# A change to a kernel

A Trainium2 kernel in raw Bass. Each change is traced through the code before it is run; then its result is given, and at the end why.

## The inputs

From the reference program:

~~~python
D_MODEL = 1024
BATCH = 1
SEQ = 256
DEPTH = 1
HEAD_DIM = 64
N_MOBA_HEADS = 6
N_DIFF_HEADS = 6
N_SB_HEADS = 6
DIFF_QK_DIM = HEAD_DIM // 2
MOBA_BLOCK = 256
MOBA_TOPK = 3
MOBA_Q_CHUNK = 64
Q_BLOCK = 128
D_FF = 2816
N_BRANCH = 3
LN_EPS = 1e-5
SUBLN_EPS = 1e-5
MOBA_W = N_MOBA_HEADS * HEAD_DIM
DIFF_QK_W = N_DIFF_HEADS * 2 * DIFF_QK_DIM
DIFF_V_W = N_DIFF_HEADS * HEAD_DIM
SB_W = N_SB_HEADS * HEAD_DIM
IN_SIZES = (MOBA_W, MOBA_W, MOBA_W, DIFF_QK_W, DIFF_QK_W, DIFF_V_W, SB_W, SB_W, SB_W, N_BRANCH * D_MODEL)
N_IN = 3 * MOBA_W + 2 * DIFF_QK_W + DIFF_V_W + 3 * SB_W + N_BRANCH * D_MODEL
F32 = jnp.float32
DEPTH_2 = 2
N_A_LAYERS = DEPTH_2 // 2
N_B_LAYERS = DEPTH_2 - N_A_LAYERS
CONV_WIDTH = 3
N_HEADS = 16
HEAD_DIM_2 = D_MODEL // N_HEADS
N_KV_GROUPS = 4
HEADS_PER_GROUP = N_HEADS // N_KV_GROUPS
CMP_BLOCK = 32
CMP_STRIDE = 16
CMP_HIDDEN = 4 * HEAD_DIM_2
SEL_BLOCK = 64
N_SELECT = 16
WINDOW = 512
N_KV_SLOTS = 6
QUERY_CHUNK = 32
EPS = 1e-6
def setup_inputs(seed=0):
    out = dict(first_inputs(seed))
    for name, value in second_inputs(seed + 1).items():
        if name != "x":
            out[name + "_2"] = value
    return out
def setup_inputs(seed=0):
    import zlib
    import numpy as np
    out = dict(_drawn_inputs(seed))
    spreads = {}
    factors = {'b_gate': 8.0,
     'diff_lambda': 3.325,
     'diff_subln_g': 8.0,
     'ffn_norm_2': 3.505,
     'kv_norm_2': 8.0,
     'cmp_pos_2': 2.876,
     'cmp_b1_2': 41.066,
     'k_norm_2': 8.0,
     'q_norm_2': 8.0}
    for name, (base, spread) in spreads.items():
        noise = np.random.default_rng([zlib.crc32(name.encode()), seed]).standard_normal(out[name].shape)
        drawn = base * np.exp(spread * noise) if base else spread * noise
        out[name] = __import__('jax').numpy.asarray(drawn.astype(out[name].dtype))
    for name, factor in factors.items():
        out[name] = (out[name] * factor).astype(out[name].dtype)
    return out
~~~

## The kernel

This version passes the check below. Parts that the changes do not touch are left out, as marked.

~~~python
from contextlib import ExitStack
import concourse.bass as bass
from concourse import mybir
F32 = mybir.dt.float32
F32R = mybir.dt.float32r
BF16 = mybir.dt.bfloat16
ALU = mybir.AluOpType
ACT = mybir.ActivationFunctionType
AX = mybir.AxisListType
P = 128
D = 1024
KC = D // P
S = 256
NT = S // P
# ... lines 15 to 21 left out
HD = 64
BW = 384
BC = BW // P
# ... lines 25 to 33 left out
GROUPS = 4
PER_GROUP = 4
# ... lines 36 to 45 left out
def two_block_kernel(nc, t, out):
# ... lines 47 to 50 left out
    with ExitStack() as ctx:
        def sb(name, shape, dt=F32):
            return ctx.enter_context(nc.sbuf_tensor(name, shape, dt))
        def sem(name):
            return ctx.enter_context(nc.semaphore(name))
# ... lines 56 to 62 left out
        z_sb = sb("z_sb", [P, NT, D])
# ... lines 64 to 72 left out
        causal = sb("causal", [P, P], BF16)
# ... lines 74 to 76 left out
        ident_b = sb("ident_b", [P, P], BF16)
        cols = sb("cols", [P, 80])
        bank = [ctx.enter_context(nc.psum_tensor(f"bank{i}", [P, 512], F32)) for i in range(8)]
        Y = [[bank[2], bank[3]], [bank[6], bank[7]]]
# ... lines 81 to 96 left out
        k_sel = sb("k_sel", [P, 2, S])
        k_win = sb("k_win", [P, 2, S])
        v_sel = sb("v_sel", [P, NT, S])
        v_win = sb("v_win", [P, NT, S])
# ... lines 101 to 103 left out
        v_cmp = sb("v_cmp", [P, GROUPS, PER_GROUP * HD])
        xc_hi, xc_lo, hid_row, cmp_w2, hid, hid_v, key_sq, key_ms, cmp_bias, kc_sq, kc_ms = layer_memory([
# ... lines 106 to 108 left out
            ("hid_v", [P, 2, GROUPS, PER_GROUP, 32], F32),
# ... lines 110 to 113 left out
        wg, wg_hi, wg_lo, branch_gate, q_ms, qT, sel_p, sel_pT, cmp_p, cmp_pT, cmp_mask, cmp_valid, cmp_row, sel_max, sel_sum, \
            sel_coef, sel_add = layer_memory([
                ("wg", [P, KC, 3 * NQ], F32), ("wg_hi", [P, KC, 3 * NQ], F32R), ("wg_lo", [P, KC, 3 * NQ], F32R),
                ("branch_gate", [P, NT, 3 * NQ], F32), ("q_ms", [P, 2, 2, NQ], F32),
                ("qT", [P, 2, PER_GROUP, S], F32),
# ... lines 119 to 121 left out
                ("sel_max", [P, 2, 8], F32), ("sel_sum", [P, 2, NT, PER_GROUP], F32), ("sel_coef", [P, 2, NT, PER_GROUP], F32),
                ("sel_add", [P, 512], F32)])
        q_n = sel_pT[:].rearrange("p a b c -> p (a b c)")[:, 0:NT * D].rearrange("p (t n c) -> p t n c", t=NT, n=2)
        gate_rows = sel_add[0:3 * NQ, 0:S]
        cmp_l = sel_add[:].rearrange("p (t h n) -> p t h n", t=NT, h=NQ)
# ... lines 127 to 216 left out
        cmp_masks = sem("cmp_masks")
        cmp_scored = sem("cmp_scored")
        cmp_shifted = sem("cmp_shifted")
        cmp_exped = sem("cmp_exped")
        cmp_weighted = sem("cmp_weighted")
        cmpT_psum = sem("cmpT_psum")
# ... lines 223 to 228 stand in the diff
        selT_psum = sem("selT_psum")
        selT_act = sem("selT_act")
        selT_dve = sem("selT_dve")
        sel_out = sem("sel_out")
        attended = sem("attended")
        consts = sem("consts")
# ... lines 235 to 274 left out
        def operand(n):
            return x_sb if n in (0, 1, 2) else z_sb
# ... lines 277 to 287 left out
        def normed_at(n, tt, which=None):
# ... lines 289 to 294 left out
        QKV = {"q, k of moba": ([(0, 256), (256, 256)], 4, 0), "k of moba, q of diff": ([(512, 256), (1152, 256)], 4, 4),
# ... lines 296 to 299 left out
        TILES = [("v of moba, sb",), ("v of diff",), ("q, k of moba",), ("k of moba, q of diff",), ("q, k of diff",),
                 ("gate", MOBA, 0), ("gate", MOBA, 1), ("q, k of sb",), ("branch", MOBA, 0), ("branch", MOBA, 1),
                 ("k, v of sb",), ("gate", DIFF, 0), ("gate", DIFF, 1), ("branch", DIFF, 0), ("branch", DIFF, 1),
                 ("gate", STICK, 0), ("gate", STICK, 1), ("branch", STICK, 0), ("branch", STICK, 1)]
        MIX_SLABS = [(i, kh) for i, what in enumerate(TILES[:16]) for kh in range(1 if what[0] == "branch" else 2)]
# ... lines 305 to 315 left out
        def ends(d):
            tile, kh = MIX_SLABS[d]
            return tile if kh == 1 or TILES[tile][0] == "branch" else None
        def branch_slab(b, half):
            return MIX_SLABS.index((TILES.index(("branch", b, half)), 0))
        def before(u):
            return u if u // HEADS == DIFF or u == 2 * HEADS else u - 1
        ROWS_A, ROWS_B = slice(0, P), slice(P, 3 * P)
        def tokens_of(x):
            return x[:, :, 0:16 * CMP_ROWS].rearrange("p a (g t) -> p a g t", t=S)
        def hidden_of(kv, hb):
            return bank[6 + kv][:, CMP_HID + hb * CMP_ROWS:CMP_HID + (hb + 1) * CMP_ROWS]
        UNITS = 2 * GROUPS
        Q_IN = [[0, 1], [6, 7]]
        Q_T = [[1, 2], [6, 7]]
        SCORES = [[3, 4, 5], [0, 1, 2]]
# ... lines 332 to 337 stand in the diff
            both = t["ffn_w_gate_up_2"][(f - 2) // 2, (f - 2) % 2]
            return both[:, 0:FF], both[:, FF:2 * FF], t["ffn_w_down_2"][(f - 2) // 2, (f - 2) % 2]
        def half_rows(w, kh):
            return w[kh * 512:(kh + 1) * 512, :].rearrange("(k p) n -> p k n", p=P)
        def inputs_before(n):
            return n + sum(k in (MIXER, NSA) for k in phases[:n])
        def width_of(k):
            n = max(m for m in range(len(phases)) if first_slab[m] <= k)
            d = k - first_slab[n]
            narrow = phases[n] == MIXER and d < len(MIX_SLABS) and TILES[MIX_SLABS[d][0]][0] in ("v of diff", "branch")
# ... lines 348 to 350 left out
        def _(sp):
# ... lines 352 to 382 left out
            for n, kind in enumerate(phases):
                s0 = first_slab[n]
                if kind == FFN:
                    gate, up, down = ffn_weights(ffn_number[n])
                    def gate_up(j, kh):
                        def pieces(slot):
                            dst = raw[:, slot, :].rearrange("p (k n) -> p k n", k=4)
                            at = slice(256 * j, 256 * (j + 1))
                            return [(dst[:, :, 0:256], half_rows(gate, kh)[:, :, at]),
# ... lines 392 to 396 left out
                    if n == 0:
                        for at, src in ((CONV_W, t["conv_w_2"][0].rearrange("w (k p) -> (w k) p", p=P)),
                                        (POS, t["cmp_pos_2"].rearrange("a (c q) d -> (a c) (q d)", q=2)),
                                        (CMP_B, t["cmp_b1_2"].rearrange("a (b p) -> (a b) p", p=P))):
                            sp.dma_start(z_sb[at:at + src.shape[0], 0, 0:P], src).then_inc(loaded_rows, 16)
                        for at, src in ((Q_NORM, t["q_norm_2"]), (K_NORM, t["k_norm_2"]), (SUBLN, t["diff_subln_g"])):
                            for twice in range(2):
                                sp.dma_start(z_sb[at:at + src.shape[0], 0, twice * HD:(twice + 1) * HD], src).then_inc(loaded_rows, 16)
                        sp.dma_start(z_sb[:, 1, 0:P], t["diff_lambda"][0].rearrange("a d -> (a d)").partition_broadcast(P)).then_inc(loaded_lam, 16)
# ... lines 406 to 411 left out
                elif kind == MIXER:
                    w = t["w_in"][0]
                    for d, (tile, kh) in enumerate(MIX_SLABS):
# ... lines 415 to 419 left out
                        if what[0] == "gate":
                            c0 = GATE0 + what[1] * D + what[2] * 512
                            load(s0 + d, columns(w, kh, [(c0, 256), (c0 + 256, 256)]))
                        elif what[0] == "branch":
# ... lines 424 to 445 left out
                elif kind == KV:
                    w = t["kv_w_2"]
                    for d, (pair, kh) in enumerate(((1, 0), (1, 1), (2, 0), (0, 0), (0, 1), (2, 1))):
                        load(s0 + d, columns(w, kh, [(512 * pair, 256), (512 * pair + 256, 256)]))
# ... lines 450 to 475 left out
        def _(pool):
# ... lines 477 to 481 left out
            pool.tensor_copy(ident_b[:], ident[:]).then_inc(consts, 1)
# ... lines 483 to 489 left out
            for m, first in ((near, 1), (causal, 0)):
                step(pool.memset(m[:], 0.0))
                step(pool.affine_select(out=m[:], in_=m[:], compare_op=ALU.is_ge, fill=MASKED, base=-first,
# ... lines 493 to 500 left out
            for n, kind in enumerate(phases):
# ... lines 502 to 511 left out
                if kind == NSA:
# ... lines 513 to 521 left out
                    for j in range(2):
                        for tt in range(NT):
                            pool.wait_ge(q_spread, NT * j + tt + 1)
                            at = slice(8 * tt, 8 * (tt + 1))
# ... lines 526 to 543 left out
        def _(act):
# ... lines 545 to 579 left out
            for n, kind in enumerate(phases):
                s0 = first_slab[n]
                if kind == MIXER:
                    def tile_out(tile):
                        what = TILES[tile]
                        if what[0] in QKV:
                            _, blocks, first = QKV[what[0]]
# ... lines 587 to 758 left out
                if kind == NSA:
                    act.wait_ge(loaded_wg, 16)
                    nc.scalar.activation(wg_hi[:], wg[:], ACT.Copy).then_inc(wg_high, 1)
                    def squares(j, tt):
# ... lines 763 to 766 left out
                        nc.scalar.activation(z_sb[:, tt, 512 * j:512 * (j + 1)], bank[Q_IN[j][tt]][:], ACT.Square).then_inc(q_squared, 1)
# ... lines 768 to 774 left out
                    def exponentials(w):
                        act.wait_ge(sel_neg, w + 1)
                        if w >= 2:
                            act.wait_ge(selT_psum, w - 1)
                            act.wait_ge(sel_weighed, w - 1)
# ... lines 780 to 795 left out
                    nc.scalar.activation(branch_gate[:], branch_gate[:], ACT.Exp, scale=-1.0).then_inc(gates_exped, 1)
# ... lines 797 to 861 left out
        def _(dve):
# ... lines 863 to 901 left out
            def layer_norm(n, tt, factor):
# ... lines 903 to 907 left out
                nc.vector.tensor_scalar(stats[:, 4 * tt + 2:4 * tt + 3], stats[:, 4 * tt + 1:4 * tt + 2], LN_EPS / factor ** 2, None,
                                        ALU.add).then_inc(spread, 1)
            def layer_norm_apply(n, tt):
# ... lines 911 to 916 left out
                nc.vector.scalar_tensor_tensor(out=xt, in0=xt, scalar=rstd, in1=gain[:, 1, :],
                                               op0=ALU.mult, op1=ALU.add).then_inc(normed, 1)
            def rms_norm(n, tt):
                dve.wait_ge(squared, NT * rms_uses[n] + tt + 1)
                nc.vector.tensor_scalar(stats[:, 10 + 2 * tt:11 + 2 * tt], stats[:, 8 + tt:9 + tt], 1.0 / D, RMS_EPS,
                                        ALU.mult, ALU.add).then_inc(spread, 1)
# ... lines 923 to 947 left out
            def small_parameters():
# ... lines 949 to 952 left out
                nc.vector.tensor_reduce(lam_col[:, 0:2], dots, AX.X, ALU.add).then_inc(lam_dots, 1)
# ... lines 954 to 958 left out
            for n, kind in enumerate(phases):
                s0 = first_slab[n]
                if kind == MIXER:
                    def tile_out(tile):
# ... lines 963 to 974 left out
                        elif what[0] == "gate":
# ... lines 976 to 981 left out
                            for tt in range(NT):
                                nc.vector.tensor_tensor(gates[:, tt, at], src[tt][:], b_gate[:, b, at], ALU.add).then_inc(gate_sum, 1)
                            dve.wait_ge(gate_sum, 4 * b + 2 * half + 2)
                            nc.vector.engine_nop().then_inc(pair_read[tile % 2], 2)
                        elif what[0] == "branch":
# ... lines 987 to 989 left out
                            for tt in range(NT):
# ... lines 991 to 994 left out
                                else:
                                    dve.wait_ge(merged, 4 * b)
                                    step(nc.vector.tensor_tensor(gates[:, tt, at], gates[:, tt, at], src[tt][:], ALU.mult))
                                    nc.vector.tensor_tensor(y, y, gates[:, tt, at], ALU.add).then_inc(merged, 1)
# ... lines 999 to 1021 left out
                    def weights_of(u):
# ... lines 1023 to 1043 left out
                        if b == DIFF:
                            step(ins)
                            for i, at in enumerate((ROWS_A, ROWS_B)):
                                ins = nc.vector.scalar_tensor_tensor(out=prob[:, 0, at], in0=prob[:, 1, at], scalar=sm[:, 2 + i:3 + i],
                                                                     in1=prob[:, 0, at], op0=ALU.mult, op1=ALU.add)
                        ins.then_inc(prob_ready, 1)
                        dve.wait_ge(prob_ready, u + 1)
                    def pair_spread(p):
                        dve.wait_ge(o_sums, p - BC + 1)
                        nc.vector.tensor_scalar(ms_d, bank[7][:, S:2 * S], 1.0 / HD, SUBLN_EPS, ALU.mult, ALU.add).then_inc(o_spread, 1)
                    def pair_norm(p):
# ... lines 1055 to 1058 left out
                        step(nc.vector.tensor_scalar(near_one, near_one, -0.5, 1.5, ALU.mult, ALU.add))
# ... lines 1060 to 1097 left out
                    tile_out(TILES.index(("branch", STICK, 0)))
                    split_to(s0 + 34)
                    tile_out(TILES.index(("gate", STICK, 1)))
                    evacuate_input(inputs_before(n) + 1, MERGED_FIRST[0:2])
                    tile_out(TILES.index(("branch", STICK, 1)))
# ... lines 1103 to 1105 left out
                if kind == CONV:
                    nc.vector.memset(conv_v[:, :, 0:2], 0.0)
                    split_to(s0 + 7)
                    for j in range(4):
# ... lines 1110 to 1116 left out
                        for k in (2 * j, 2 * j + 1):
# ... lines 1118 to 1120 left out
                            for tap in (1, 0):
                                step(nc.vector.scalar_tensor_tensor(out=a, in0=conv_v[:, k, tap:tap + S], scalar=w[tap],
                                                                    in1=a, op0=ALU.mult, op1=ALU.add))
# ... lines 1124 to 1133 left out
                if kind == KV:
# ... lines 1135 to 1153 left out
                    def keys_spread(slot):
                        dve.wait_ge(key_squared, NT * (slot + 1))
                        ms = key_ms[:, slot, 0, :]
                        step(nc.vector.tensor_reduce(ms, key_sq[:, slot, :, :].rearrange("p t (g d) -> p (t g) d", g=GROUPS), AX.X, ALU.add))
                        nc.vector.tensor_scalar(ms, ms, 1.0 / HD, RMS_EPS, ALU.mult, ALU.add).then_inc(key_spread, 1)
                    def keys_norm(slot):
                        dve.wait_ge(key_rstd, slot + 1)
                        dve.wait_ge(values_ready, NT * (slot + 1))
                        for tt in range(NT):
                            each = key_ms[:, slot, 1, tt * GROUPS:(tt + 1) * GROUPS].unsqueeze(2).to_broadcast([P, GROUPS, HD])
                            src = bank[2 * slot + tt][:, 0:S]
                            ins = nc.vector.tensor_tensor(key_n[:, slot, tt, :].rearrange("p (g d) -> p g d", g=GROUPS),
                                                          src.rearrange("p (g d) -> p g d", g=GROUPS), each, ALU.mult)
# ... lines 1167 to 1170 left out
                    for kv in range(2):
                        dve.wait_ge(xc_high, 1 + 4 * (kv + 1))
                        for gp in range(2):
                            src = bank[4 + kv][HD * gp:HD * (gp + 1), :].rearrange("p (b m) -> p b m", b=2)
                            for on in range(2):
                                part = slice(HD * on, HD * (on + 1))
# ... lines 1177 to 1184 left out
                    for kv in range(2):
                        split_to(s0 + 11 + kv)
                        dve.wait_ge(hidT_psum, kv + 1)
                        for hb in range(2):
                            c0 = CMP_B + 2 * kv + hb
                            ins = nc.vector.tensor_tensor(cmp_bias[:, kv, hb:hb + 1], hidden_of(kv, hb)[:, GROUPS * 16:GROUPS * 16 + 1],
                                                          cols[:, c0:c0 + 1], ALU.add)
                        ins.then_inc(bias_ready, 1)
                    dve.wait_ge(hid_ready, 4)
                    for hb in range(2):
                        for r in range(PER_GROUP):
# ... lines 1196 to 1199 left out
                    nc.vector.tensor_scalar(kc_ms[:, 1:2], kc_ms[:, 0:1], 1.0 / HD, RMS_EPS, ALU.mult, ALU.add).then_inc(kc_spread, 1)
                    dve.wait_ge(cmp_psum, 2)
                    for r in range(PER_GROUP):
                        part = slice(32 * r, 32 * (r + 1))
# ... lines 1204 to 1209 left out
                if kind == NSA:
                    dve.wait_ge(wg_high, 1)
                    nc.vector.tensor_tensor(wg_lo[:], wg[:], wg_hi[:].bitcast(F32), ALU.subtract).then_inc(wg_ready, 1)
                    def queries_spread(j, tt):
                        dve.wait_ge(q_squared, NT * j + tt + 1)
                        ms = q_ms[:, j, 0, 8 * tt:8 * (tt + 1)]
                        step(nc.vector.tensor_reduce(ms, z_sb[:, tt, 512 * j:512 * (j + 1)].rearrange("p (h d) -> p h d", h=8), AX.X, ALU.add))
                        nc.vector.tensor_scalar(ms, ms, 1.0 / HD, RMS_EPS, ALU.mult, ALU.add).then_inc(q_spread, 1)
                    def queries_norm(j, tt):
                        dve.wait_ge(q_rstd, NT * j + tt + 1)
                        for gp in range(2):
                            at = 256 * gp
                            each = q_ms[:, j, 1, 8 * tt + 4 * gp:8 * tt + 4 * gp + 4].unsqueeze(2).to_broadcast([P, PER_GROUP, HD])
                            ins = nc.vector.tensor_tensor(q_n[:, tt, j, :].rearrange("p (r g d) -> p r g d", r=PER_GROUP, g=2)[:, :, gp, :],
                                                          bank[Q_IN[j][tt]][:, at:at + 256].rearrange("p (r d) -> p r d", r=PER_GROUP),
                                                          each, ALU.mult)
# ... lines 1226 to 1241 left out
                    def per_query(x):
                        return x[:].unsqueeze(2).to_broadcast([P, NT, NQ, 16])
                    def per_head(x):
                        return x.unsqueeze(3).to_broadcast([P, NT, NQ, 16])
                    def row_maxima(w):
# ... lines 1247 to 1249 left out
                        for b in range(3):
                            heads = 4 if b == 0 else 2
                            to = sel_max[:, w % 2, 0:4] if b == 0 else sel_max[:, w % 2, 2 + 2 * b:4 + 2 * b]
                            ins = nc.vector.tensor_reduce(to, bank[SCORES[w % 2][b]][:].rearrange("p (r m) -> p r m", r=heads), AX.X, ALU.max)
                        step(ins)
                        nc.vector.tensor_scalar(sel_max[:, w % 2, :], sel_max[:, w % 2, :], -1.0, None, ALU.mult).then_inc(sel_neg, 1)
                    def transposed_weights(w):
                        dve.wait_ge(selT_psum, w + 1)
                        if w >= 2:
# ... lines 1259 to 1287 stand in the diff
                    dve.wait_ge(gates_psum, 1)
                    nc.vector.tensor_copy(gate_rows, bank[2][0:3 * NQ, 0:S]).then_inc(gate_rows_out, 1)
                    queries_out(1, 0)
                    dve.wait_ge(gatesT_psum, 1)
                    gate_of = branch_gate[:].rearrange("p t n -> p (t n)")
                    nc.vector.tensor_copy(gate_of, bank[2][:, S:S + NT * 3 * NQ]).then_inc(gates_out, 1)
                    queries_out(1, 1)
                    split_to(s0 + 6)
                    dve.wait_ge(gates_exped, 1)
                    step(nc.vector.tensor_scalar(gate_of, gate_of, 1.0, None, ALU.add))
# ... lines 1298 to 1302 left out
                    def masked(j):
                        dve.wait_ge(cmp_scored, j + 1)
                        for gp in range(2):
                            for tt in range(NT):
                                o = cmp_l[:, tt, :, :].rearrange("p (j g r) n -> p j g r n", j=2, g=2)[:, j, gp, :, :]
                                src = bank[6 + j][:, tt * S:(tt + 1) * S].rearrange("p (j r g n) -> p j r g n", j=2, r=PER_GROUP, g=2)[:, j, :, gp, :]
                                mask = cmp_mask[:, tt, :].unsqueeze(1).to_broadcast([P, PER_GROUP, 16])
                                ins = nc.vector.tensor_tensor(o, src, mask, ALU.add)
# ... lines 1311 to 1322 left out
                    step(nc.vector.tensor_reduce(total, cmp_l, AX.X, ALU.add))
                    step(nc.vector.reciprocal(total, total))
                    dve.wait_ge(branch_gates, 1)
                    gate = branch_gate[:].rearrange("p t (h c) -> p t h c", c=3)[:, :, :, 0]
                    step(nc.vector.tensor_tensor(total, total, gate, ALU.mult))
                    step(nc.vector.tensor_tensor(cmp_l, cmp_l, per_query(cmp_valid), ALU.mult))
                    nc.vector.tensor_tensor(cmp_p[:, :, :, 0:16], cmp_l, per_head(total), ALU.mult).then_inc(cmp_weighted, 1)
                    row_maxima(3)
                    transposed_weights(2)
# ... lines 1332 to 1339 stand in the diff
                    dve.wait_ge(cmp_added, NT)
                    row_maxima(4)
                    split_to(s0 + 7)
                    for w in range(3, UNITS):
                        transposed_weights(w)
                        if w == 3:
                            add_unit(1)
# ... lines 1347 to 1354 left out
                if kind == FFN:
# ... lines 1356 to 1362 left out
                    def feature_tile(j):
                        done = joined_before[n] + j - token_tiles(n)
                        split_to(s0 + 2 * j + LEAD)
                        for fb in range(4):
                            part, joined = ((silu, gate_joined), (h, up_joined))[fb // 2]
                            dve.wait_ge(low_half, 4 * done + fb + 1)
                            ins = nc.vector.tensor_tensor(part[:, fb % 2, :], FEATURES[j % 2][fb][:, 0:S], part[:, fb % 2, :], ALU.add)
# ... lines 1370 to 1392 left out
                    def keys_out(slot, b):
                        dve.wait_ge(keyT_psum, slot + 1)
                        nc.vector.tensor_scalar((k_sel, k_win)[slot][:].rearrange("p b m -> p (b m)"), bank[b][:],
                                                cols[:, K_NORM + 1 + slot:K_NORM + 2 + slot], None, ALU.mult).then_inc(keys_ready, 1)
                    for j in range(3):
                        tile(j)
                        if behind_kv(n) and j == 1:
                            dve.wait_ge(kcT_psum, 1)
                            for gp in range(2):
                                part = slice(HD * gp, HD * (gp + 1))
# ... lines 1403 to 1417 left out
        def _(pe):
            def product(o, x_hi, x_lo, wh, wl, first, last_one, shared=False):
                nc.tensor.matmul(o, x_lo, wh, start=first, stop=False, skip_group_check=shared)
                nc.tensor.matmul(o, x_hi, wl, start=False, stop=False, skip_group_check=shared)
                return nc.tensor.matmul(o, x_hi, wh, start=False, stop=last_one, skip_group_check=shared)
# ... lines 1423 to 1438 left out
            def project(n, s0, slabs, lhs_hi, lhs_lo, ready, second_free=None, behind_first=None):
                def part(d, tiles, known=False):
                    hi, lo = slab_view((s0 + d) % SLOTS, 2, D)
                    each = [(c, slice(tt * P, (tt + 1) * P), slice(half * 512, (half + 1) * 512), Y[tt][half][:])
# ... lines 1443 to 1445 left out
                    for c, toks, at, o in each:
                        nc.tensor.matmul(o, lhs_hi[:, 2 * d + c, toks], hi[:, c, at], start=d == 0 and c == 0, stop=False,
                                         skip_group_check=True)
                    for c, toks, at, o in each:
                        nc.tensor.matmul(o, lhs_lo[:, 2 * d + c, toks], hi[:, c, at], start=False, stop=False, skip_group_check=True)
                    if not known:
                        pe.wait_ge(low_ready, s0 + d + 1)
                    for c, toks, at, o in each:
                        ins = nc.tensor.matmul(o, lhs_hi[:, 2 * d + c, toks], lo[:, c, at], start=False, stop=d == slabs - 1 and c == 1,
                                               skip_group_check=True)
                    return ins
                first = slabs - tail(n)
                for d in range(first):
# ... lines 1459 to 1468 left out
                for tt in range(NT):
                    for d in range(first, slabs):
# ... lines 1471 to 1479 left out
            def feature_slab(k, kh, banks, blocks):
                hi, lo = slab_view(k % SLOTS, 4, 512)
                pe.wait_ge(high_ready, k + 1)
                for c in range(4):
                    for fb in range(blocks):
                        at, o = slice(fb * P, (fb + 1) * P), banks[fb // 2][:, (fb % 2) * S:(fb % 2 + 1) * S]
                        nc.tensor.matmul(o, hi[:, c, at], xT_hi[:, 4 * kh + c, :], start=kh == 0 and c == 0 and fb % 2 == 0, stop=False,
                                         skip_group_check=True)
                        nc.tensor.matmul(o, hi[:, c, at], xT_lo[:, 4 * kh + c, :], start=False, stop=False, skip_group_check=True)
                pe.wait_ge(low_ready, k + 1)
                for c in range(4):
                    for fb in range(blocks):
                        at, o = slice(fb * P, (fb + 1) * P), banks[fb // 2][:, (fb % 2) * S:(fb % 2 + 1) * S]
                        ins = nc.tensor.matmul(o, lo[:, c, at], xT_hi[:, 4 * kh + c, :], start=False, stop=kh == 1 and c == 3,
                                               skip_group_check=True)
# ... lines 1495 to 1502 left out
            def token_slab(k, kh, width, at, dst, shared=False, tiles=range(NT)):
                hi, lo = slab_view(k % SLOTS, 4, width)
                each = [(c, tt, slice(tt * P, (tt + 1) * P)) for c in range(4) for tt in tiles]
                pe.wait_ge(high_ready, k + 1)
                for c, tt, toks in each:
                    nc.tensor.matmul(dst(tt), xT_hi[:, 4 * kh + c, toks], hi[:, c, at], start=kh == 0 and c == 0 and not (shared and tt),
                                     stop=False, skip_group_check=True)
                for c, tt, toks in each:
                    nc.tensor.matmul(dst(tt), xT_lo[:, 4 * kh + c, toks], hi[:, c, at], start=False, stop=False, skip_group_check=True)
                pe.wait_ge(low_ready, k + 1)
                for c, tt, toks in each:
                    ins = nc.tensor.matmul(dst(tt), xT_hi[:, 4 * kh + c, toks], lo[:, c, at], start=False, stop=kh == 1 and c == 3,
                                           skip_group_check=True)
# ... lines 1516 to 1533 left out
            def gates_in(half, kh, tt):
                ins = token_slab(first_slab[CONV_AT] + 2 * half + kh, kh, 512, slice(0, 512), lambda tt: bank[2 * half + tt][:], tiles=[tt])
# ... lines 1536 to 1546 left out
            for n, kind in enumerate(phases):
                s0 = first_slab[n]
                if kind == FFN:
# ... lines 1550 to 1626 left out
                    for j in range(1, 3):
# ... lines 1628 to 1634 left out
                        if n == 0 and j == 1:
                            pe.wait_ge(loaded_rows, 16 * 9)
                            nc.tensor.transpose(bank[7][:, 0:ROWS], z_sb[0:ROWS, 0, 0:P], ident[0:ROWS, 0:ROWS]).then_inc(cols_psum, 1)
# ... lines 1638 to 1641 left out
                if kind == MIXER:
                    def slab(d, tokens=range(NT)):
                        tile, kh = MIX_SLABS[d]
                        what, k, banks = TILES[tile], s0 + d, pair_of(tile)
                        if kh == 0 and 2 <= tile < len(TILES) - 1:
                            pe.wait_ge(pair_read[tile % 2], pair_reads(tile))
                        if what[0] == "gate":
                            ins = token_slab(k, kh, 512, slice(0, 512), lambda tt: banks[tt][:])
                        elif what[0] == "branch":
# ... lines 1651 to 1653 left out
                            for c in range(BC):
                                for tt in range(NT):
                                    toks = slice(tt * P, (tt + 1) * P)
                                    ins = product(banks[tt][:], oT_hi[:, c, toks], oT_lo[:, c, toks], hi[:, c, :], lo[:, c, :],
                                                  c == 0, c == BC - 1)
                        else:
                            spans, blocks, _ = QKV[what[0]]
                            width = sum(c for _, c in spans)
                            if blocks:
                                ins = feature_slab(k, kh, banks, blocks)
                            if blocks == 2:
                                ins = token_slab(k, kh, width, slice(256, 512), lambda tt: banks[1][:, tt * 256:(tt + 1) * 256], True)
                            if blocks == 0:
                                ins = token_slab(k, kh, width, slice(0, width), lambda tt: banks[tt][:, 0:width], tiles=tokens)
# ... lines 1668 to 1672 left out
                    def scores(u):
# ... lines 1674 to 1676 left out
                        for m in range(2 if b == DIFF else 1):
                            dst = bank[4 + (m if b == DIFF else u % 2)]
                            size = 32 if b == DIFF else HD
                            rows_at = slice(HD * (hd % 2) + 32 * m, HD * (hd % 2) + 32 * m + size)
                            q, key = qk[rows_at, 2 * BC * b + hd // 2, :], qk[rows_at, 2 * BC * b + BC + hd // 2, :]
                            if b == STICK:
                                for tt in range(NT):
                                    toks = slice(tt * P, (tt + 1) * P)
                                    o = dst[:, 2 * tt * P:(2 * tt + 1) * P]
                                    nc.tensor.matmul(o, q[:, toks], key[:, toks], start=True, stop=False)
                                    nc.tensor.matmul(o, ident_b[:], near[:], start=False, stop=True)
                                ins = nc.tensor.matmul(dst[:, P:2 * P], q[:, P:S], key[:, 0:P], start=True, stop=True)
                            else:
                                nc.tensor.matmul(dst[:, ROWS_A], q[:, 0:P], key[:, 0:P], start=True, stop=True)
                                ins = nc.tensor.matmul(dst[:, ROWS_B], q[:, P:S], key, start=True, stop=True)
# ... lines 1692 to 1752 left out
                    transpose_input(z_sb, MERGED_FIRST[0:2])
                    slab(ROUND[-1][-1])
                    def second_half():
                        pe.wait_ge(merged, 12)
                        transpose_input(z_sb, MERGED_FIRST[2:4])
# ... lines 1758 to 1781 left out
                if kind == KV:
                    def keys_values(d, slot, kh, tt):
                        ins = token_slab(s0 + d, kh, 512, slice(0, 512), lambda tt: bank[2 * slot + tt][:], tiles=[tt])
# ... lines 1785 to 1793 left out
                    for kv in range(2):
                        pe.wait_ge(xc_ready, 1 + 4 * (kv + 1))
                        for part in range(2):
# ... lines 1797 to 1800 left out
                            for c in range(8):
                                chunk = 8 * part + c
                                at = slice(2 * chunk, 2 * chunk + 16 * CMP_ROWS - 15, 16)
# ... lines 1804 to 1806 left out
                            for c in range(8):
                                chunk = 8 * part + c
                                at = slice(2 * chunk, 2 * chunk + 16 * CMP_ROWS - 15, 16)
# ... lines 1810 to 1816 left out
                if kind == NSA:
                    def transpose_queries(j):
                        pe.wait_ge(q_normed, NT * (j + 1))
                        for rp in range(2):
                            for r in range(2):
                                for tt in range(NT):
                                    at = slice((2 * rp + r) * P, (2 * rp + r + 1) * P)
# ... lines 1824 to 1837 left out
                    def queries_at(j, kh, tt):
                        pe.wait_ge(xT_ready, 4 * inputs_before(n) + 2 * tt + kh + 1)
                        ins = token_slab(s0 + 2 * j + kh, kh, 512, slice(0, 512), lambda tt: bank[Q_IN[j][tt]][:], tiles=[tt])
# ... lines 1841 to 1847 left out
                    queries_at(1, 0, 0)
                    queries_at(0, 0, 1)
                    queries_at(0, 1, 1)
                    queries_at(1, 1, 0)
                    queries_at(1, 0, 1)
                    transpose_queries(0)
                    queries_at(1, 1, 1)
# ... lines 1855 to 1876 stand in the diff
                        for b in range(3):
                            for i in range(4):
                                at = slice(i * P, (i + 1) * P)
# ... lines 1880 to 1886 stand in the diff
                            pe.wait_ge(attended, w - 1)
                        for tt in range(NT):
# ... lines 1889 to 1894 stand in the diff
                        ins.then_inc(sel_out, 1)
                    pe.wait_ge(qT_ready, 2)
                    pe.wait_ge(consts, 2)
                    def compressed_scores(j):
                        pe.wait_ge(qT_ready, 2 * j + 2)
                        for tt in range(NT):
                            for r in range(PER_GROUP):
                                at = tt * S + (j * PER_GROUP + r) * 32
                                ins = nc.tensor.matmul(bank[6 + j][:, at:at + 32], qT[:, j, r, tt * P:(tt + 1) * P], k_cmp[:, j, :], start=True, stop=True)
                        ins.then_inc(cmp_scored, 1)
                    def compressed_out(tt):
                        for g in range(GROUPS):
                            o = bank[CMP_OUT[g // 2]][:, (g % 2) * S:(g % 2 + 1) * S]
# ... lines 1908 to 1925 left out
                    pe.wait_ge(attended, 1)
                    for tt in range(NT):
                        for g in range(GROUPS):
                            p = cmp_p[:, tt, PER_GROUP * g:PER_GROUP * (g + 1), :].rearrange("p r n -> p (r n)")
                            ins = nc.tensor.transpose(bank[CMP_OUT[tt]][:, g * P:(g + 1) * P], p, ident[:])
# ... lines 1931 to 1948 left out
                    pe.wait_ge(attended, UNITS // 2)
                    transpose_input(z_sb, HALVES_FIRST[0:2])
                    outputs(UNITS - 1)
                    project(n, s0 + 4, KC // 2, xT_hi, xT_lo, lambda d: pe.wait_ge(xT_ready, first_input + (2 if d < 2 else 4)),
                            second_free=lambda: pe.wait_ge(attended, UNITS),
                            behind_first=lambda: transpose_input(z_sb, HALVES_FIRST[2:4]))
# ... lines 1955 to 1973 left out
~~~

## The check

Each version is built for the chip and then run in the instruction-level simulator with its race detector on. The run must end, and the outputs must be finite and agree with the reference within bounds. A version can fail by a data race, a semaphore race, a deadlock, NaN or inf, wrong values, a read of memory that it has not written, or a refusal by the build. The simulator fills memory that was never written with NaN and refuses most reads of bytes that still belong to an earlier tile.

## Change 1, to the kernel above

~~~diff
--- before.py
+++ after.py
@@ -223,6 +223,7 @@
         cmpT_ready = sem("cmpT_ready")
         cmp_out = sem("cmp_out")
         sel_scored = sem("sel_scored")
+        sel_even = sem("sel_even")
         sel_neg = sem("sel_neg")
         sel_exped = sem("sel_exped")
         sel_weighed = sem("sel_weighed")
@@ -332,6 +333,13 @@
         CMP_OUT = [6, 7]
         def score_place(tt, r):
             return (0, slice(r * P, (r + 1) * P)) if tt == 0 else (1 + r // 2, slice((r % 2) * S, (r % 2 + 1) * S))
+        def heads_of(w):
+            pair, rest = w // 4, (w // 2) % 2
+            return [(2 * pair + i // 2, 2 * rest + i % 2) for i in range(PER_GROUP)]
+        def unit_columns(x, w):
+            pair, rest = w // 4, (w // 2) % 2
+            return x[:, :, 512 * pair:512 * (pair + 1)].rearrange("p t (g r n) -> p t g r n", g=2, r=2)[:, :, :, rest, :]
+        SCORE_ORDER = [(0, 0), (1, 2), (0, 1), (1, 3), (0, 2), (1, 0), (0, 3), (1, 1)]
         def ffn_weights(f):
             if f < 2:
                 return t["ffn_w_gate"][0, f], t["ffn_w_up"][0, f], t["ffn_w_down"][0, f]
@@ -1259,29 +1267,31 @@
                             dve.wait_ge(sel_out, w - 1)
                         nc.vector.tensor_copy(sel_pT[:, w % 2, 2, :], bank[SCORES[w % 2][2]][:]).then_inc(selT_dve, 1)
                     def weigh(w):
-                        g, branch = w // 2, 1 + w % 2
+                        pair, rest, branch = w // 4, (w // 2) % 2, 1 + w % 2
                         dve.wait_ge(sel_exped, w + 1)
                         dve.wait_ge(branch_gates, 1)
                         step(nc.vector.reciprocal(sel_sum[:, w % 2, :, :], sel_sum[:, w % 2, :, :]))
-                        gate = branch_gate[:].rearrange("p t (h c) -> p t h c", c=3)[:, :, PER_GROUP * g:PER_GROUP * (g + 1), branch]
-                        nc.vector.tensor_tensor(sel_coef[:, w % 2, :, :], sel_sum[:, w % 2, :, :], gate, ALU.mult).then_inc(sel_weighed, 1)
+                        gate = branch_gate[:].rearrange("p t (q g e r c) -> p t q g e r c", q=2, g=2, e=2, c=3)[:, :, pair, :, rest, :, branch]
+                        nc.vector.tensor_tensor(sel_coef[:, w % 2, :, :].rearrange("p t (g r) -> p t g r", g=2),
+                                                sel_sum[:, w % 2, :, :].rearrange("p t (g r) -> p t g r", g=2), gate, ALU.mult).then_inc(sel_weighed, 1)
                     def add_unit(w):
-                        g = w // 2
                         dve.wait_ge(sel_weighed, w + 1)
                         dve.wait_ge(sel_out, w + 1)
-                        each = sel_coef[:, w % 2, :, :].rearrange("p t r -> p (t r)").unsqueeze(2).to_broadcast([P, NT * PER_GROUP, HD])
+                        z_w = unit_columns(z_sb[:], w)
                         if w == 0:
                             for tt in range(NT):
-                                at = slice(tt * PER_GROUP, (tt + 1) * PER_GROUP)
-                                ins = nc.vector.tensor_tensor(z_sb[:, tt, 0:S].rearrange("p (r d) -> p r d", d=HD),
-                                                              bank[6][:].rearrange("p (r d) -> p r d", d=HD)[:, at, :], each[:, at, :], ALU.mult)
+                                for i in (0, 2):
+                                    at = slice(tt * PER_GROUP + i, tt * PER_GROUP + i + 2)
+                                    each = sel_coef[:, 0, tt, i:i + 2].unsqueeze(2).to_broadcast([P, 2, HD])
+                                    ins = nc.vector.tensor_tensor(z_w[:, tt, i // 2, :].rearrange("p (r d) -> p r d", d=HD),
+                                                                  bank[6][:].rearrange("p (r d) -> p r d", d=HD)[:, at, :], each, ALU.mult)
                             ins.then_inc(attended, 1)
                             dve.wait_ge(attended, 1)
                             return
+                        each = sel_coef[:, w % 2, :, :].rearrange("p t r -> p (t r)").unsqueeze(2).to_broadcast([P, NT * PER_GROUP, HD])
                         step(nc.vector.tensor_tensor(sel_add[:].rearrange("p (r d) -> p r d", d=HD),
                                                      bank[6 + w % 2][:].rearrange("p (r d) -> p r d", d=HD), each, ALU.mult))
-                        zg = z_sb[:, :, 256 * g:256 * (g + 1)]
-                        nc.vector.tensor_tensor(zg, zg, sel_add[:].rearrange("p (t n) -> p t n", t=NT), ALU.add).then_inc(attended, 1)
+                        nc.vector.tensor_tensor(z_w, z_w, sel_add[:].rearrange("p (t g n) -> p t g n", t=NT, g=2), ALU.add).then_inc(attended, 1)
                         dve.wait_ge(attended, w + 1)
                     row_maxima(0)
                     queries_norm(1, 1)
@@ -1332,8 +1342,10 @@
                     weigh(2)
                     def add_compressed(tt):
                         dve.wait_ge(cmp_out, tt + 1)
-                        nc.vector.tensor_tensor(z_sb[:, tt, 0:S], bank[CMP_OUT[0]][:, 0:S], z_sb[:, tt, 0:S], ALU.add)
-                        nc.vector.tensor_copy(z_sb[:, tt, S:2 * S], bank[CMP_OUT[0]][:, S:2 * S])
+                        first = bank[CMP_OUT[0]][:].rearrange("p (g r n) -> p g r n", g=2, r=2)
+                        z_of = z_sb[:, tt, 0:2 * S].rearrange("p (g r n) -> p g r n", g=2, r=2)
+                        nc.vector.tensor_tensor(z_of[:, :, 0, :], first[:, :, 0, :], z_of[:, :, 0, :], ALU.add)
+                        nc.vector.tensor_copy(z_of[:, :, 1, :], first[:, :, 1, :])
                         nc.vector.tensor_copy(z_sb[:, tt, 2 * S:4 * S], bank[CMP_OUT[1]][:]).then_inc(cmp_added, 1)
                     add_compressed(0)
                     add_compressed(1)
@@ -1855,22 +1867,24 @@
                     def query(g, r, tt):
                         return qT[HD * (g % 2):HD * (g % 2 + 1), g // 2, r, tt * P:(tt + 1) * P]
                     def scores(w):
-                        g, keys = w // 2, (k_sel, k_win)[w % 2]
-                        key = keys[HD * (g % 2):HD * (g % 2 + 1), g // 2, :]
+                        keys, heads = (k_sel, k_win)[w % 2], heads_of(w)
                         if w >= 2:
                             pe.wait_ge(selT_act, w - 1)
                             pe.wait_ge(selT_dve, w - 1)
                         banks = [bank[i] for i in SCORES[w % 2]]
                         for b in range(3):
-                            heads = 4 if b == 0 else 2
-                            o = banks[b][:].rearrange("p (r m) -> p r m", r=heads)[:, :, (S - P) * (b > 0):]
-                            nc.tensor.matmul(o, ident_b[:], causal[:].unsqueeze(1).to_broadcast([P, heads, P]), start=True, stop=False,
+                            blocks = 4 if b == 0 else 2
+                            o = banks[b][:].rearrange("p (r m) -> p r m", r=blocks)[:, :, (S - P) * (b > 0):]
+                            nc.tensor.matmul(o, ident_b[:], causal[:].unsqueeze(1).to_broadcast([P, blocks, P]), start=True, stop=False,
                                              skip_group_check=True)
-                        for tt in range(NT):
-                            for r in range(PER_GROUP):
-                                b, at = score_place(tt, r)
-                                ins = nc.tensor.matmul(banks[b][:, at], query(g, r, tt), key[:, 0:P * (tt + 1)], start=False, stop=True,
-                                                       skip_group_check=True)
+                        for tt, i in SCORE_ORDER:
+                            (g, r), (b, at) = heads[i], score_place(tt, i)
+                            key = keys[HD * (g % 2):HD * (g % 2 + 1), g // 2, 0:P * (tt + 1)]
+                            if (tt, i) == (0, 2):
+                                pe.wait_ge(sel_even, w + 1)
+                            ins = nc.tensor.matmul(banks[b][:, at], query(g, r, tt), key, start=False, stop=True, skip_group_check=True)
+                            if (tt, i) == (0, 1):
+                                ins.then_inc(sel_even, 1)
                         ins.then_inc(sel_scored, 1)
                     def transpose_weights(w):
                         pe.wait_ge(sel_exped, w + 1)
@@ -1880,7 +1894,7 @@
                                 ins = nc.tensor.transpose(bank[SCORES[w % 2][b]][:, at], sel_p[:, w % 2, b, at], ident[:])
                         ins.then_inc(selT_psum, 1)
                     def outputs(w):
-                        g, values = w // 2, (v_sel, v_win)[w % 2]
+                        values, heads = (v_sel, v_win)[w % 2], heads_of(w)
                         pe.wait_ge(selT_act, w + 1)
                         pe.wait_ge(selT_dve, w + 1)
                         if w >= 2:
@@ -1889,6 +1903,7 @@
                             for r in range(PER_GROUP):
                                 b, at = score_place(tt, r)
                                 o = bank[6 + w % 2][:, (tt * PER_GROUP + r) * HD:(tt * PER_GROUP + r + 1) * HD]
+                                g = heads[r][0]
                                 for key_tile in range(tt + 1):
                                     p = sel_pT[:, w % 2, b, at.start + key_tile * P:at.start + (key_tile + 1) * P]
                                     ins = nc.tensor.matmul(o, p, values[:, key_tile, g * HD:(g + 1) * HD], start=key_tile == 0, stop=key_tile == tt)
~~~

### Trace

1. The hunks in order.
 - Hunk 1: new semaphore `sel_even`.
 - Hunk 2: `heads_of`, `unit_columns` and `SCORE_ORDER`. A unit now takes two heads from each of two groups instead of four heads of one group.
 - Hunk 3: `weigh` and `add_unit`, touching `branch_gate`, `sel_sum`, `sel_coef`, `sel_add`, `z_sb` and banks 6/7.
 - Hunk 4: `add_compressed`, touching `z_sb` columns 0:512 and bank 6.
 - Hunk 5: `scores` on TensorE, touching banks 3,4,5 / 0,1,2, `qT`, the keys and `sel_even`.
 - Hunks 6 and 7: `outputs`, the value columns per head.

2. Head mapping. `heads_of(0)` is [(0,0),(0,1),(1,0),(1,1)] and `heads_of(2)` is [(0,2),(0,3),(1,2),(1,3)]. `heads_of(7)` has pair 1, rest 1: [(2,2),(2,3),(3,2),(3,3)]. For each branch (w%2), units w = 0,2,4,6 cover 16 distinct heads, and the odd units do the same. Coverage is complete.

3. Do two row tiles now write one bank together? Even groups sit on partitions 0-63 and odd groups on 64-127. The Trainium skill (PSUM) says that different row tiles may not access one bank at the same time, and that software must keep them apart. `SCORE_ORDER` for w=0, with banks 3,4,5 as b=0,1,2:
 - (0,0): head (0,0), even, b0.
 - (1,2): odd, b = 1+2//2 = 2.
 - (0,1): even, b0, increments `sel_even`.
 - (1,3): odd, b2.
 - (0,2): odd, b0, after `pe.wait_ge(sel_even, w + 1)`.
 - (1,0): even, b1.
 - (0,3): odd, b0.
 - (1,1): even, b1.

 Bank b1 sees only even rows and b2 only odd rows. Only b0 sees both, and its even writers are (0,0) and (0,1). The increment is attached to the matmul (0,1) itself, so it fires on completion, and (0,0) precedes it in a queue whose matmuls complete in order. The odd b0 writers (0,2) and (0,3) come after the wait. This closes inside one unit.

4. Does the causal seed collide with (1,2)? The seed for b2 has K=128 and is the last of the three; two instructions later (1,2) writes b2 from rows 64-127. The seed occupies those same rows, so (1,2) is not on a disjoint row tile and cannot run beside it; it streams after it. Between units, the next seeds again use all 128 rows and go to the other bank triple. `transpose_weights` and `outputs` have full-K operands too. For the seed and `(1, 2)`, closed by the operand shapes.

5. `has_written` under the new order. Each seed has `start=True` and comes before every score. For b0 it covers all 512 columns, so the scores add. For b1 and b2 it covers columns 128:256 of each 256-block; the other columns have cleared bits, so the 256-wide score overwrites there and adds on the diagonal tile. No score has `start=True`, so reordering cannot clear anything.

6. Can `sel_even` hang or be met wrongly? One increment per `scores(w)`, and TensorE waits for w+1 on its own earlier instruction. Only one increment exists per unit and the next comes after the wait, so the value is exactly w+1. This relies on units being called as w=0,1,..., as `sel_scored` also does in `row_maxima`'s partner; the calls are in left-out lines. The old `selT_act` and `selT_dve` waits remain before the seeds. `sel_scored` is on (1,1), last issued, and in-order matmul completion covers (0,3) in the other row tile.

7. Are the operands ready? w=0..3 use pair 0 and w=4..7 pair 1; previously g=w//2 gave g//2 = 0 and 1 over the same units. `pe.wait_ge(qT_ready, 2)` guards pair 0 and `compressed_scores(1)` waits for 4. `k_sel` and `k_win` are written whole by `keys_out`, both partition halves, so group 1's keys exist once group 0's do. Query and key use the same base `HD * (g % 2)`, so they are a legal row tile.

8. `outputs`: `g = heads[r][0]`, with r the position i. For i=2 in unit 0, g=1, so the values are columns 64:128. The weights are addressed by `score_place(tt, r)`, the same position the score was written to. The output column is (tt*4+i)*64. K is 128 here, so no row tiles. Consistent.

9. `weigh`: 48 = q2·g2·e2·r2·c3, so r=2 is inferred. The flat index is 24q+12g+6e+3r+c, that is head 8q+4g+2e+r, and group 2q+g has inner head 2e+r. Indexed by pair, rest and branch it gives [P,2,2,2]; `sel_sum` and `sel_coef` with (g r) match position i=2g+r. Three free dims per operand: the Trainium skill names `tensor_tensor`'s layout as three 3-D patterns, and this fits three free dims as `cmp_l` times `per_head(total)` also uses. Legal.

10. `unit_columns(z, w)`: 512 = g2·r2·n128. Unit 0 is columns 0:128 and 256:384; unit 2 is 128:256 and 384:512; unit 7 is 640:768 and 896:1024. Head (1,0) belongs at 256, as required.
 - For w=0, tt=1, i=2: `at` = 6:8, coefficient `sel_coef[:,0,1,2:4]`, destination z columns 256:384. Shapes are [P,2,64] on all three.
 - For w≥1, `sel_add` as (t g n) with n=128 follows position order. One PSUM input at most in each instruction. `step` separates the product from the sum.

11. Is z read before it is written? Unit 1 shares unit 0's columns. Unit 2 needs 128:256 and 384:512, which unit 0 no longer writes. `add_compressed` copies exactly `z_of[:, :, 1, :]`, adds into `z_of[:, :, 0, :]`, and copies 512:1024. The add reads unit 0's columns, after `dve.wait_ge(attended, 1)` in `add_unit(0)`. Bank 6 read as (g r n) matches the compressed outputs, with group g at (g%2)*256. `dve.wait_ge(cmp_added, NT)` precedes `add_unit(1)`, called at w == 3, and so all later units. The three writes of one tt are disjoint and the last carries the increment on a FIFO engine. No NaN is read.

12. Does the output path still see finished halves? `pe.wait_ge(attended, UNITS // 2)` means units 0-3: pair 0, both rests, both branches, that is columns 0:512. The second half waits for 8. These totals cover the same columns as groups 0 and 1 did. Bank reuse, `attended` at w-1, is by unit number and unaffected.

13. The hidden exponentials and row maxima work by score position. The visible maxima use 4, 2 and 2 blocks without any group index, and the only mask is causal, common to all heads. The ACT lines left out cannot be checked, but the score layout by position is unchanged.

14. Weighing. No fault follows from the printed lines. The riskiest access is the odd-row write (0,2) into b0 after even-row writes; `pe.wait_ge(sel_even, w + 1)` with the increment on (0,1) closes it. The second is unit 2's first accumulation into z, closed by `nc.vector.tensor_copy(z_of[:, :, 1, :], first[:, :, 1, :])`. What remains open is one more semaphore and the unseen call order. The forecast is a pass.

Verdict before the run: it passes the check (chance of passing: 88 in 100).

### Result

The version passed the check. It also gave the right result on a Trainium2 chip.

## Why change 1 passed

A near version failed with a data race:

~~~text
PsumBankConflict: PSUM bank conflict (core 0): PE WRITE(bank3) and the earlier PE WRITE(bank3) both use PSUM bank 3, partitions 0-31, and nothing orders them: the earlier instruction is PE instruction #7115 and engine PE is only synchronized with PE instructions through #7097. PSUM collision: two Tensor Engine matmuls from different row tiles (stationary operands at SBUF partitions 0 and 64, tiling mode 64x128) write the same PSUM bank quadrant (partitions 0-127 and 0-127) without ordering. The PE array runs different row tiles of one tiling mode concurrently; on trn2 this is NRT error 1004 (PSUM_COLLISION) at 4 or more fp32 columns per matmul and silently wrong sums at 1-2 columns.
[cut]
~~~

From that version to this one:

~~~diff
--- before.py
+++ after.py
@@ -224,4 +224,5 @@
         cmp_out = sem("cmp_out")
         sel_scored = sem("sel_scored")
+        sel_even = sem("sel_even")
         sel_neg = sem("sel_neg")
         sel_exped = sem("sel_exped")
@@ -1880,5 +1881,9 @@
                             (g, r), (b, at) = heads[i], score_place(tt, i)
                             key = keys[HD * (g % 2):HD * (g % 2 + 1), g // 2, 0:P * (tt + 1)]
+                            if (tt, i) == (0, 2):
+                                pe.wait_ge(sel_even, w + 1)
                             ins = nc.tensor.matmul(banks[b][:, at], query(g, r, tt), key, start=False, stop=True, skip_group_check=True)
+                            if (tt, i) == (0, 1):
+                                ins.then_inc(sel_even, 1)
                         ins.then_inc(sel_scored, 1)
                     def transpose_weights(w):
~~~

The change splits a unit between an even and an odd group, so its score matmuls read `qT` and the keys at partitions 0 and 64: two row tiles. The rule comes from the Trainium skill (PSUM) and the message: two row tiles of one tiling mode may not write one bank quadrant unordered, and issue order on TensorE does not order them.

`score_place` puts all four `tt == 0` blocks in one bank: heads 0 and 1 from even rows, 2 and 3 from odd rows. `SCORE_ORDER` only spaces these writes out. What orders them is the increment of `sel_even` on the matmul for `(0, 1)` and `pe.wait_ge(sel_even, w + 1)` before `(0, 2)`. The other two banks receive scores from one row tile each: `(1, 0)`, `(1, 1)` even and `(1, 2)`, `(1, 3)` odd.

The near version lacks exactly these lines. Its message names bank 3, `SCORES[0][0]`, row tiles at partitions 0 and 64, and an earlier instruction #7115 while the engine is synchronized only through #7097. The pair is likely `(0, 1)` and then `(0, 2)` of an even unit; the message does not give the heads. The passing version ran in the simulator and gave the right result on the chip; the near version on a chip is not run.

The trace in hindsight. The forecast was right, and step 3 decided it: it found that only the first bank receives both row tiles and closed that with the increment on `(0, 1)` and the wait before `(0, 2)`. The near version's race confirms the hazard.

Step 11 has one false phrase: "128:256 and 384:512, which unit 0 no longer writes". The old unit 0 wrote only 0:256, so it had never written 384:512. The conclusion stands, since `nc.vector.tensor_copy(z_of[:, :, 1, :], first[:, :, 1, :])` fills both ranges.

Step 6 rested on the left-out order of the unit calls, and step 13 on left-out ScalarE lines; the pass settles both doubts for this version.

To carry over. When a regrouping makes matmuls with stationary operands at partitions 0 and 64 share work, list each PSUM bank's writers by row tile, and for a bank with both, look for an explicit drain or a wait on TensorE before the first matmul of the other tile that shows the last matmul of the one complete, as a semaphore raised by that matmul does; spacing in issue order is not enough.
